# A change to a kernel

A Trainium2 kernel in Tile. Each change is traced through the code before it is run; then its result is given, and at the end why.

## The inputs

From the reference program:

~~~python
D_MODEL = 1024
BATCH = 1
SEQ = 2048
DEPTH = 1
DEC_BATCH = 8
DEC_SEQ = 4
PAST_LEN = 16384
PAGE_SIZE = 128
MIX_WIDTH = D_MODEL
SSM_WIDTH = MIX_WIDTH // 2
SSM_GROUP = 16
SSM_GROUPS = SSM_WIDTH // SSM_GROUP
SSM_STATE = 64
RET_WIDTH = MIX_WIDTH - SSM_WIDTH
RET_HEADS = 4
RET_HEAD_DIM = RET_WIDTH // RET_HEADS
RET_CHUNK = 128
ROPE_BASE = 10000.0
MEM_LEN = 256
MEM_HEADS = 4
MEM_HEAD_DIM = D_MODEL // MEM_HEADS
D_FF = 4 * D_MODEL
PROJ_WIDTH = SSM_WIDTH + 4 * RET_WIDTH
EPS = 1e-6
DT_MIN = 1e-3
DT_MAX = 1e-1
kernel_name = "hymba_s5_retnet_memxattn_step"
F32 = jnp.float32
~~~

The reference program's inputs, by name, type and shape:

~~~text
x_prompt: float32 [1, 2048, 1024]
x_sample: float32 [8, 4, 1024]
mem_prompt: float32 [1, 256, 1024]
state_s5_re: float32 [1, 8, 32, 64]
state_s5_im: float32 [1, 8, 32, 64]
state_ret: float32 [1, 8, 4, 128, 128]
cache_mem_k: float32 [1, 8, 256, 4, 256]
cache_mem_v: float32 [1, 8, 256, 4, 256]
g_mix: float32 [1, 1024]
w_in: float32 [1, 1024, 2560]
lam_re: float32 [1, 32, 64]
lam_im: float32 [1, 32, 64]
log_dt: float32 [1, 32]
b_re: float32 [1, 32, 64, 16]
b_im: float32 [1, 32, 64, 16]
c_re: float32 [1, 32, 16, 64]
c_im: float32 [1, 32, 16, 64]
d_skip: float32 [1, 512]
w_glu: float32 [1, 512, 512]
ret_gn: float32 [1, 512]
w_out: float32 [1, 1024, 1024]
g_xattn: float32 [1, 1024]
g_mem: float32 [1, 1024]
w_mq: float32 [1, 1024, 1024]
w_mk: float32 [1, 1024, 1024]
w_mv: float32 [1, 1024, 1024]
w_mo: float32 [1, 1024, 1024]
g_mlp: float32 [1, 1024]
w_up: float32 [1, 1024, 4096]
w_down: float32 [1, 4096, 1024]
g_final: float32 [1024]
~~~

## The kernel

This version passes the check below. Parts that the changes do not touch are left out, as marked.

~~~python
from collections import deque
from contextlib import ExitStack
import numpy as np
import concourse.bass as bass
import concourse.tile as tile
from concourse import mybir
from concourse._compat import with_exitstack
F32 = mybir.dt.float32
F32R = mybir.dt.float32r
I32 = mybir.dt.int32
AF = mybir.ActivationFunctionType
ALU = mybir.AluOpType
PSUM = bass.MemoryType.PSUM
DRAM = bass.MemoryType.DRAM
P = 128
D = 1024
# ... lines 17 to 20 left out
BT = 512
NBLK = SEQ // BT
SB = 1
TM_ = BT + NS
KT = D // P
HEADS = 4
# ... lines 27 to 36 left out
HQ = TM_ // 2
JOBS = ("A11", "A12", "S2", "S1", "S3", "S4", "A22")
GAMMA = [1.0 - 2.0 ** (-5.0 - h) for h in range(HEADS)]
SET = {"e_v": 0, "e_v1": 2, "e_u": 1, "e_u1": 1, "e_q": 2, "e_q0": 1, "e_k": 1, "e_k0": 0, "e_g": 2, "e_g0": 1,
# ... lines 41 to 44 left out
    "x_qm": 1, "x_pm": 2, "x_qs": 2, "x_vm": 1, "x_p1": 0, "x_p2": 0, "x_t1": 2, "x_t2": 2, "x_t3": 1, "x_sq": 2,
    "x_rq": 1, "x_sr": 2, "lo": 0, "l_mk": 0, "l_mv": 0, "l_wq": 0, "l_wo": 0, "l_q": 0, "l_k": 0, "l_g": 1,
    "l_o": 0, "l_o1": 5, "l_mo": 2, "l_mo1": 1, "l_up": 5, "l_dn": 0, "l_s0": 0, "l_s1": 2, "l_s2": 0, "l_s3": 4,
    "l_gl": 0, "n_cl": 21, "n_fa": 2, "n_u": 4, "n_g": 4, "ml1": 2350, "ml2": -1050, "ld1": -1150, "sc1": -550,
    "sb1": 300, "sb2": 650, "sb3": 200, "sb4": 700, "sb5": -350, "sb7": 150, "sb8": 400, "sg1": 350, "sg2": 300,
    "sw1": 500, "re2": 300, "re3": 400, "re4": -600, "re5": 550, "rs2": 950, "rs3": 100, "rs4": -550, "rs5": 200,
    "lc1": 3100, "kv1": 7400, "at0": -1000, "at1": 0, "at2": 1200, "at3": -1500, "at5": 2050, "sk1": 1700,
# ... lines 52 to 58 stand in the diff
        self.raw = self.hl = self.lo = self.again = self.into = None
        self.tag = tag
        self.keep = False
class Side:
    def __init__(self, gen, wake):
        self.gen, self.wake, self.last, self.done = gen, wake, 0.0, False
class Model:
    RATE = {"V": (65.0, 1.042), "A": (80.0, 0.834), "G": (140.0, 2.11)}
    def __init__(self):
        self.free = dict(V=0.0, A=0.0, G=0.0, SP=0.0, DMA=0.0)
        self.bufs, self.rings, self.last, self.table = {}, {}, 0.0, None
    def name(self, tile, ring, bufs):
        self.bufs[tile.name] = dict(w={}, r={}, prev=None, ring=(self.rings.setdefault(ring, []), bufs))
        return tile
    def where(self, ap):
        dims = [tuple(d) for d in ap.ap]
        p0 = p1 = 0
        lo = ap.offset
        if ap.space != DRAM:
            row, n = dims.pop(0)
            if row:
                p0, lo = divmod(lo, row)
            p1 = p0 + n
        dims = sorted((abs(s), n) for s, n in dims if n > 1)
        w = 1 + sum((n - 1) * s for s, n in dims[:-1])
        s, n = dims[-1] if dims else (1, 1)
        return p0, p1, lo, lo + (n - 1) * s + w, s, w
    @staticmethod
    def meet(x, y):
        if x[1] and (x[1] <= y[0] or y[1] <= x[0]) or x[3] <= y[2] or y[3] <= x[2]:
            return False
        if x[4] == y[4] and x[5] <= x[4] and y[5] <= y[4]:
            d = (y[2] - x[2]) % x[4]
            return d < x[5] or x[4] - d < y[5]
        return True
    def buf(self, ap):
        d = self.bufs.setdefault(ap.name, dict(w={}, r={}, prev=None, ring=None))
        if d["ring"] is not None:
            ring, bufs = d["ring"]
            d["prev"] = ring[-bufs] if len(ring) >= bufs else None
            ring.append(ap.name)
            d["ring"] = None
        return d
    @staticmethod
    def lag(a, b):
        if a == "DMA":
            return 950.0
        if b == "DMA":
            return 1200.0
        if "PE" in (a, b):
            return 0.0 if a == b else 210.0
        return 90.0 if a == "G" else 140.0
    def after(self, eng, outs, ins, look=False):
        t = 0.0
        for ap in ins:
            x = self.where(ap)
            for y, (u, e) in self.buf(ap)["w"].items():
                if u > t - 1000.0 and self.meet(x, y):
                    t = max(t, u + self.lag(e, eng))
        for ap in outs:
            x, d = self.where(ap), self.buf(ap)
            for k in "wr":
                for y, (u, e) in d[k].items():
                    if e != eng and u > t - 1000.0 and self.meet(x, y):
                        t = max(t, u + self.lag(e, eng))
            p = self.bufs.get(d["prev"])
            if p is not None:
                for k in "wr":
                    for u, e in p[k].values():
                        if e != eng:
                            t = max(t, u + self.lag(e, eng))
                if not look:
                    d["prev"] = None
        return t
    def note(self, eng, outs, ins, end):
        for k, aps in (("w", outs), ("r", ins)):
            for ap in aps:
                self.buf(ap)[k][self.where(ap)] = (end, eng)
    def ready(self, *aps):
        return max((u + self.lag(e, "V") for ap in aps for u, e in self.buf(ap)["w"].values()), default=0.0)
    def done(self, eng, name, outs, ins, func=None):
# ... lines 140 to 142 left out
        if name == "dma_start":
            t = self.free["SP"] = max(self.free["SP"] + 60.0, self.after("DMA", outs, ins) - 1200.0)
            t = max(t + 1200.0, self.free["DMA"])
            end = t + 91.0 + 4.0 * n * outs[0].shape[0] / 360.0
            self.free["DMA"] = end
# ... lines 148 to 150 left out
        end = max(self.free[eng], self.after(eng, outs, ins)) + c + r * n
# ... lines 152 to 154 left out
        self.free[eng] = end
        self.last = max(self.last, end)
        self.note(eng, outs, ins, end)
class Engine:
    def __init__(self, model, eng, key):
        self.model, self.eng, self.key = model, eng, key
    def __getattr__(self, name):
        f = getattr(self.eng, name)
        def call(*args, **kw):
            outs = [x for x in ([kw["out"]] if "out" in kw else list(args[:1])) + [kw.get("accum_out")] if x is not None]
            ins = [x for x in list(args[0 if "out" in kw else 1:]) + [v for k, v in kw.items() if k not in ("out", "accum_out")]
                   if isinstance(x, bass.AP)]
            self.model.done(self.key, name, outs, ins, args[2] if name == "activation" else None)
            return f(*args, **kw)
        return call
class Either:
    def __init__(self, model, engines, key):
        self.model, self.engines, self.key = model, engines, key
    def __getattr__(self, name):
        def call(*args, **kw):
            i = SET[self.key]
            if i == 2:
                out = kw["out"] if "out" in kw else args[0]
                ins = [x for x in list(args[1:]) + [kw.get("in0"), kw.get("in1")] if isinstance(x, bass.AP)]
                n = int(np.prod(out.shape[1:]))
                when = []
                for e in self.engines:
                    c, r = Model.RATE[e.key]
                    when.append(max(self.model.free[e.key], self.model.after(e.key, [out], ins, True)) + c + r * n)
                i = int(when[1] < when[0])
            return getattr(self.engines[i], name)(*args, **kw)
        return call
class Pool:
    def __init__(self, model, pool, name):
        self.model, self.pool, self.key = model, pool, name
# ... lines 190 to 195 stand in the diff
    def spawn(self, gen, *aps):
        s = Side(gen, max(self.clock, self.model.ready(*aps)))
        self.sides.append(s)
        return s
    def resume(self, s):
        last, self.model.last = self.model.last, 0.0
        try:
            x = next(s.gen)
            s.last = self.model.last + (SET[x] if isinstance(x, str) else 200)
            if x is None or isinstance(x, str):
                s.wake = max(self.clock, s.last)
            elif isinstance(x, list):
                s.wake = max(self.clock, self.model.ready(*x))
            else:
                s.wake = max(s.wake, self.clock) + x
        except StopIteration:
            s.done = True
# ... lines 213 to 218 stand in the diff
        while True:
            due = [s for s in self.sides if s.wake <= self.clock]
            if not due:
                return
            self.resume(min(due, key=lambda s: s.wake))
    def join(self, s):
        self.until(lambda: s.done)
    def until(self, cond):
        while not cond():
            self.resume(min(self.sides, key=lambda x: x.wake))
    def finish(self, todo):
        for u in todo:
            if u.lo is not None:
                u.lo()
                u.lo = None
    def run(self, main):
        todo, end = deque(), False
        while True:
            while not end and sum(i.src is not None for i in todo) < AHEAD + self.far:
                i = next(main, None)
                if i is None:
                    end = True
                    break
                todo.append(i)
            if not todo:
                break
            units = [i for i in todo if i.src is not None]
            it = todo.popleft()
            if it.src is not None:
                for n, u in enumerate(units[:AHEAD + self.far]):
                    if u.raw is None:
                        u.raw = self.load(u.src, u.into)
                    if n <= AHEAD - it.tight and u.hl is None:
                        u.hl, u.lo = (self.keep if u.keep else self.split)(u.raw, u.eng)
                    if n == 0 and u.lo is not None:
                        u.lo()
                        u.lo = None
                for n, _ in enumerate(it.fn(it.hl)):
                    self.poll()
                    if n == SET[it.tag]:
                        self.finish(todo)
                self.finish(todo)
            elif it.again is not None:
                for _ in it.fn(it.again.hl):
                    self.poll()
            elif it.side is not None:
                self.join(it.side())
            elif it.cond is not None:
# ... lines 267 to 270 left out
        while self.sides:
            self.join(self.sides[0])
@with_exitstack
def tile_decoder_step(ctx: ExitStack, tc: tile.TileContext, ins: dict, outs: dict):
    nc = tc.nc
    model = Model()
    V, A, G, SY = (Engine(model, e, k) for e, k in ((nc.vector, "V"), (nc.scalar, "A"), (nc.gpsimd, "G"), (nc.sync, "SP")))
    T = nc.tensor
    def E(key):
        return Either(model, (V, G), key)
    def lasting(name, **kw):
        return Pool(model, ctx.enter_context(tc.tile_pool(name=name, bufs=1, **kw)), name)
    const, wpool, dram, com, psum = (lasting("const"), lasting("wpool"), lasting("dram", space=DRAM), lasting("com"),
                                     lasting("psum", space=PSUM))
# ... lines 285 to 287 left out
    A.activation(warm, ones, AF.Square)
# ... lines 289 to 291 left out
    def ctile(name, shape, now=False):
# ... lines 293 to 295 left out
        else:
            late.append((t, name))
# ... lines 298 to 312 left out
    V.tensor_scalar(gnh, ret_gn, 0.5, None, op0=ALU.mult)
# ... lines 314 to 316 left out
    cat_d = dram.tile([KT, P, NTOK], F32, tag="cat_d", name="cat_d")
# ... lines 318 to 327 left out
    def dense(name="dn"):
        return psum.tile([P, 512], F32, tag="dn", name=name, bufs=4)
    def aux(name="ax"):
        return psum.tile([P, 512], F32, tag="ra", name=name, bufs=2)
    side, held = ["sa"], {"zps": False}
# ... lines 333 to 335 left out
    def xin():
        return com.tile([P, TM_], F32, tag="x", name="x", bufs=3)
    def act():
        return com.tile([P, 2, TM_], F32R, tag="act", name="act", bufs=NA)
    def zact():
        return com.tile([P, 2, TM_], F32R, tag="z", name="z", bufs=4)
    def load_unit(src, into=None):
        raw = into() if into else wpool.tile([P, 1024], F32, tag="raw", name="raw", bufs=3)
# ... lines 344 to 351 left out
    def split_unit(raw, eng, pool=None, tag="whl", bufs=NW):
# ... lines 353 to 362 left out
    od = Order(model, load_unit, split_unit)
# ... lines 364 to 392 left out
        V.tensor_tensor(out=t, in0=y, in1=y, op=ALU.mult)
        V.scalar_tensor_tensor(out=t, in0=t, scalar=-0.1875, in1=x, op0=ALU.mult, op1=ALU.mult)
        V.scalar_tensor_tensor(out=y, in0=t, scalar=0.5625, in1=y, op0=ALU.add, op1=ALU.mult)
        V.tensor_tensor(out=t, in0=y, in1=y, op=ALU.mult)
        V.scalar_tensor_tensor(out=t, in0=t, scalar=1.0 / 0.140625, in1=x, op0=ALU.mult, op1=ALU.mult)
        V.scalar_tensor_tensor(out=t, in0=t, scalar=-10.0 / 3.0, in1=t, op0=ALU.add, op1=ALU.mult)
        V.scalar_tensor_tensor(out=y, in0=t, scalar=5.0, in1=y, op0=ALU.add, op1=ALU.mult)
# ... lines 400 to 432 left out
    def spread(dst, rs, t, last=None, row=None):
        nt = min(t, BT) // P
        b = aux("sp")
        if row is not None:
            W = [8, 4, P]
# ... lines 438 to 456 left out
    def s5_setup(sp):
# ... lines 458 to 477 left out
        mul, add, sub = ALU.mult, ALU.add, ALU.subtract
# ... lines 479 to 525 left out
        bufs = []
# ... lines 527 to 603 left out
        tt(a, b_, add, out=a)
# ... lines 605 to 706 left out
    def all_tables(jt, fhf, fl, hpi):
        W = [P, 4, 129]
        jb = jt.unsqueeze(1).to_broadcast(W)
        for b in range(4):
            by = lambda f: f[:, 4 * b:4 * b + 4].unsqueeze(2).to_broadcast(W)
# ... lines 712 to 742 left out
    def pt(name, shape, tag, bufs=1, dt=F32):
        return pool[name].tile(list(shape), dt, tag=tag, name=tag, bufs=bufs)
    def call(f):
        return Item(f)
# ... lines 747 to 869 left out
        return com.tile(list(shape), F32, tag=f"xr{i % NX}", name=name)
    def shared_acc():
        return com.tile([P, TM_], F32, tag="acc", name="acc")
    def mk(shape, tag, bufs=1, dt=F32):
# ... lines 874 to 877 left out
    def mb(shape, tag, bufs=1, dt=F32):
# ... lines 879 to 889 left out
    def mix_take(B, k, x, rest=None):
# ... lines 891 to 902 left out
        else:
            sq = mk((P, TM_), "tmp", 3)
# ... lines 905 to 921 left out
    def mix_scale(B):
        t, c0, acc = B["t"], B["c0"], B["acc"]
# ... lines 924 to 943 left out
            raw = wpool.tile([P, 1024], F32, tag="raw", name="raw", bufs=3)
# ... lines 945 to 1069 left out
    def s5_chain(B):
# ... lines 1071 to 1098 left out
        if B["sample"]:
# ... lines 1100 to 1103 left out
            W = [NS, 4, 4, 32]
# ... lines 1105 to 1108 left out
                    V.tensor_tensor(out=ue, in0=B["us"][:, 4 * be:4 * be + 4].unsqueeze(2).to_broadcast(W),
                                    in1=stm.unsqueeze(1).unsqueeze(3).to_broadcast(W), op=ALU.mult)
# ... lines 1111 to 1119 left out
        for be in range(4):
# ... lines 1121 to 1137 left out
        V.tensor_tensor(out=A_, in0=vr, in1=co1, op=ALU.mult)
        V.tensor_tensor(out=B_, in0=vi, in1=si1, op=ALU.mult)
        E("x_s1").tensor_tensor(out=A_, in0=A_, in1=B_, op=ALU.add)
        V.tensor_tensor(out=C_, in0=vr, in1=si1, op=ALU.mult)
        yield "sb1"
        V.tensor_tensor(out=B_, in0=vi, in1=co1, op=ALU.mult)
# ... lines 1144 to 1171 left out
        py = aux2("py")
# ... lines 1173 to 1228 left out
        A.activation(gl, y, AF.Square, scale=4.0)
# ... lines 1230 to 1232 left out
        A.activation(gl, gl, AF.Tanh, scale=4.0 * 0.7978845608028654)
        yield "sg2"
        V.scalar_tensor_tensor(out=gl, in0=gl, scalar=1.0, in1=y, op0=ALU.add, op1=ALU.mult)
# ... lines 1236 to 1282 left out
    def retention(B, h, H, last):
        while any(not s.done for s in last):
# ... lines 1285 to 1297 left out
        V.tensor_tensor(out=scs, in0=psc.rearrange("p (a b) -> p a b", a=4),
                        in1=rmask[:, h, :].unsqueeze(1).to_broadcast([P, 4, P]), op=ALU.mult)
# ... lines 1300 to 1304 left out
        prev = [S[h]] + [Sv[:, c, :] for c in range(3)]
# ... lines 1306 to 1315 left out
        V.scalar_tensor_tensor(out=S[h], in0=prev[3], scalar=gc, in1=pkv[:, cs[3]], op0=ALU.mult, op1=ALU.add)
# ... lines 1317 to 1338 left out
        V.scalar_tensor_tensor(out=sg[:, :BT], in0=pt_, scalar=gnh[:, h:h + 1], in1=gate[:, :BT],
                               op0=ALU.mult, op1=ALU.mult)
# ... lines 1341 to 1411 left out
    def glu_items(B):
        t, c0 = B["t"], B["c0"]
        yield Item(None, side=lambda: B["s5"])
        for u in range(2):
            def done(oo, out, u=u):
# ... lines 1417 to 1422 left out
                th = mk((P, TM_), "tmp", 3)
# ... lines 1424 to 1431 left out
        yield call(lambda: B.__setitem__("glu", True))
    def mixer_items():
        yield opener("mixa")
        yield call(mix_init)
        yield opener("s5s")
        first = list(proj_v(blk[0]))
        def start():
            M["set"] = od.spawn(s5_setup(pool["s5s"]))
            blk[0]["ld"] = od.spawn(first_load(blk[0], first, M["set"]))
            od.resume(blk[0]["ld"])
            blk[0]["ld"].wake = 1e18
        yield call(start)
        for B in blk:
            nxt = blk[B["b"] + 1] if B["b"] + 1 < NBLK else None
            yield from first if B["b"] == 0 else proj_v(B)
            n, m = (HEADS, HEADS) if nxt is not None else (SET["n_u"], SET["n_g"])
            for h in range(HEADS + 1):
                if h == m and B["b"]:
                    yield from glu_items(blk[B["b"] - 1])
                if nxt is None and h >= HEADS - 2:
                    def early(h=h):
                        if h == HEADS - 2:
                            M["ld"] = od.spawn(mem_load())
                        od.resume(M["ld"])
                    yield call(early)
                if h == n:
                    if nxt is not None:
                        yield call(lambda N=nxt: mix_begin(N))
# ... lines 1460 to 1462 left out
            if B["b"] == 0:
# ... lines 1464 to 1466 left out
                yield call(lambda: blk[0].__setitem__("s5", od.spawn(s5_chain(blk[0]), blk[0]["uT"])))
        yield Item(None, side=lambda: rets[-1])
# ... lines 1469 to 1472 left out
        for n, it in enumerate(mem_items()):
            if n > 6 and n % 5 < 2:
                it.into = lambda n=n: more(n % 5)
            if n == 7:
                yield call(lambda: setattr(od, "far", 2 + SET["n_fa"]))
            if n == 28:
                yield call(lambda: setattr(od, "far", 2))
            if n == SET["n_cl"]:
                M["hold"] = True
                yield call(lambda: blk[0].__setitem__("cl", od.spawn(cat_load(blk[0]))))
            yield it
            if n == 27:
                yield call(lambda: M.pop("hold"))
        yield from out_items(blk[0])
        yield call(lambda: od.spawn(late_chain(blk[0])))
        yield from glu_items(blk[-1])
        def finish():
            while od.sides:
                od.join(od.sides[0])
            SY.dma_start(outs["s5s"], blk[SB]["hn"])
# ... lines 1493 to 1496 left out
        yield call(finish)
        yield closer("mixb")
        yield closer("mixa")
    def rk(shape, tag, bufs=1, dt=F32):
        return pt("rest", shape, tag, bufs, dt)
    def actl():
        return rk((P, 2, TM_), "actl", NL, F32R)
    def squares(B, o, t, lo=0):
        x, c = B["x"][o], slice(lo, t)
        if o == 0:
            if lo == 0:
                B["acc"] = shared_acc()
            A.activation(B["acc"][:, c], x[:, c], AF.Square)
        elif lo:
            if o > 1:
                V.tensor_tensor(out=B["acc"][:, c], in0=B["acc"][:, c], in1=B["sq"][:, c], op=ALU.add)
            B["sq"] = rk((P, TM_), "relu", 2)
            A.activation(B["sq"][:, c], x[:, c], AF.Square)
        else:
            sq = rk((P, TM_), "relu", 2) if "rest" in pool else xin()
            A.activation(sq[:, c], x[:, c], AF.Square)
            (V if "tail" in B else E("x_rq")).tensor_tensor(out=B["acc"][:, c], in0=B["acc"][:, c], in1=sq[:, c], op=ALU.add)
    def rest_stats(B, tag, t):
        cols = tok_cols(B["acc"], t)
        if t > BT:
            cols.append((B["acc"][:, BT:t], NS))
        return stats(pool["rest"], B["acc"], cols, tag)
# ... lines 1524 to 1526 left out
    def normed_split(B, o, gain, hs, t):
        hs[o] = a = act() if o < KT - 4 or "rest" not in pool else zact()
# ... lines 1529 to 1531 left out
    def normed(B, o, gain, hs, t):
        B["lo"].append(normed_split(B, o, gain, hs, t))
        squares(B, o, t)
# ... lines 1535 to 1538 left out
    def cat_load(B):
        t, c0 = B["t"], B["c0"]
        B["cats"], cs = [], []
        def dma():
            ci = xin()
            SY.dma_start(ci[:, :t], cat_d[len(cs), :, c0:c0 + t])
            cs.append(ci)
        dma()
        dma()
        for k in range(KT):
            if k == NA - 4 and B["b"] == 0:
# ... lines 1550 to 1555 stand in the diff
            split(a[:, :, :t], cs[k][:, :t])
            B["cats"].append(a)
    def x_load(B, ks):
        for k in ks:
            x = wide(KT * B["b"] + k, (P, TM_), "x")
            SY.dma_start(x[:, :B["t"]], ins["xT"][k, :, B["c0"]:B["c0"] + B["t"]])
            B.setdefault("x", []).append(x)
    def late_norm(B, n=KT):
# ... lines 1564 to 1567 left out
        for j in B["late"][:n]:
            squares(B, j, B["t"])
        del B["late"][:n]
    def late_chain(B):
        while B["late"]:
            late_norm(B, 1)
            yield "lc1"
    def out_items(B):
        B["hs"] = [None] * KT
        B["late"] = late = []
        B["lo"] = []
        yield Item(None, side=lambda: B["cl"])
        if B["b"] == 0:
            yield call(lambda: x_load(B, range(KT)))
        for o in range(KT):
            def done(_, out, o=o):
# ... lines 1584 to 1587 left out
                if B["sample"]:
                    if o == 0:
                        M["xs"] = rk((P, KT, NS), "xs")
                    G.tensor_copy(M["xs"][:, o], B["x"][o][:, BT:TM_])
                if B["more"]:
                    G.tensor_copy(B["x"][o][:, BT:TM_], M["xs"][:, o])
                if o < 2 or KT - 4 <= o < KT - 1 and B["b"] > 0:
                    normed(B, o, g_xat, B["hs"], B["t"])
                else:
                    late.insert(0, o) if o == KT - 1 and B["b"] > 0 else late.append(o)
                if o == KT - 1 and B["b"] > 0:
                    late_norm(B)
            yield fm_item(ins["w_out"][o], one, lambda: B["cats"], B["t"], done, eng=ve("e_o1" if o % 2 else "e_o"), tag="l_o1" if o % 2 else "l_o")
    def score_items(B, h):
        keep = []
        def hold(hl):
            keep.append(hl.rearrange("p s (k m) -> p s k m", k=4))
            yield
        def both(hl):
            ws = keep + [hl.rearrange("p s (k m) -> p s k m", k=4)]
            ks = (0, 1, 4, 5, 6, 7, 2, 3)
            for pair in range(2):
# ... lines 1610 to 1616 left out
                for n, (k, j) in enumerate(order):
                    t = 2 * pair + j
                    for i, (a, b) in enumerate(PASSES):
                        mm(out[j], B["hs"][k][:, a, t * P:(t + 1) * P], ws[k // 4][:, b, k % 4, :],
# ... lines 1621 to 1623 left out
                od.spawn(softmax(B, h, pair, out), *out)
# ... lines 1625 to 1628 left out
    def softmax(B, h, pair, out):
        while "sc" not in B:
            yield 200
        sc, pr = B["sc"], slice(2 * pair, 2 * pair + 2)
        if pair == 0:
            while h and B.get("ad", 0) < h:
                yield 200
            B["p", h] = rk((P, 4, MEM), "p")
            B["pm", h] = [rk((P, 4), x) for x in ("mx", "nb", "sm")]
# ... lines 1638 to 1641 left out
        V.scalar_tensor_tensor(out=nb[:, pr], in0=mx[:, pr], scalar=-1.0, in1=sc[:, pr],
                               op0=ALU.mult, op1=ALU.mult)
# ... lines 1644 to 1656 left out
        for m in range(2):
# ... lines 1658 to 1662 left out
            res.append(a)
# ... lines 1664 to 1666 left out
    def att_scale(B):
        yield SET["at0"]
        rs = rest_stats(B, "nx", B["t"])
        B["sc"] = sc = rk((P, 4), "sc")
        V.tensor_scalar(sc, rs[:, :4], 1.0 / 16.0, None, op0=ALU.mult)
        if B["sample"]:
            M["ssc"] = rk((NS, 1), "ssc")
            V.tensor_scalar(M["ssc"], rs[:NS, 4:5], 1.0 / 16.0, None, op0=ALU.mult)
    def sample_keep(B):
        M["hss"] = t = rk((P, 2, NB, 2, NS), "pmk", 1, F32R)[:, 0]
        for k in range(KT):
            G.tensor_copy(t[:, k], B["hs"][k][:, :, BT:TM_].bitcast(F32))
# ... lines 1679 to 1730 left out
        V.tensor_tensor(out=s1, in0=ps[:NS], in1=s1, op=ALU.add)
# ... lines 1732 to 1740 left out
        V.tensor_tensor(out=q[:, :, :, 1], in0=src, in1=q[:, :, :, 0].bitcast(F32), op=ALU.subtract)
# ... lines 1742 to 1747 left out
        V.tensor_tensor(out=x, in0=pp.rearrange("p (o c) -> p o c", o=4), in1=x, op=ALU.add)
# ... lines 1749 to 1764 left out
        V.tensor_tensor(out=s1, in0=ss[:NS], in1=s1, op=ALU.add)
        mx, sm = rk((NS, 1), "smx"), rk((NS, 1), "ssm")
        V.tensor_reduce(mx, s1, axis=mybir.AxisListType.X, op=ALU.max)
        V.tensor_scalar(mx, mx, sc, -1.0, op0=ALU.mult, op1=ALU.mult)
        A.activation(s1, s1, AF.Exp, bias=mx, scale=sc, accum_out=sm)
        V.reciprocal(sm, sm)
        V.tensor_scalar(s1, s1, sm, None, op0=ALU.mult)
# ... lines 1772 to 1789 left out
        V.tensor_tensor(out=o1, in0=ps[:NS], in1=o1, op=ALU.add)
# ... lines 1791 to 1796 left out
        V.tensor_tensor(out=o[:, :, 1], in0=src, in1=o[:, :, 0].bitcast(F32), op=ALU.subtract)
# ... lines 1798 to 1810 left out
    def mo_last(B, u, ahead):
# ... lines 1812 to 1815 left out
        def both(hl):
            ws = {HEADS - 2: keep, HEADS - 1: several(hl, 4, 2)}
# ... lines 1818 to 1836 left out
    def attention_items(B):
# ... lines 1838 to 1857 left out
        last = [list(mo_last(B, u, ahead)) for u in range(2)]
        for u in range(2):
            yield from last[u]
    def mlp_items(B, nxt):
# ... lines 1862 to 1864 left out
        def mlp_scale():
            yield SET["ms0"]
            rs = rest_stats(B, "nm", t)
            yield "ms1"
            rb = rk((P, TM_), "rb")
            yield from spread(rb, rs, t, 4, rk((P, TM_), "sq"))
# ... lines 1871 to 1873 left out
        def up_items(g):
            a_of[g] = res = []
            for m in range(4):
                def done(_, out):
                    def ev():
                        a = actl()
                        r, r2 = rk((P, TM_), "relu", 2), rk((P, TM_), "sq")
# ... lines 1881 to 1883 left out
                        A.activation(a[:, 0, :t], r[:, :t], AF.Square)
# ... lines 1885 to 1887 left out
                        res.append(a)
                    ev() if "mrb" in B else pend.append(ev)
                yield fm_item(ins["w_up"][4 * g + m], one, lambda: B["hm"], t, done, eng=ve("e_up1" if m % 2 else "e_up"), tag="l_up")
        def down_items(g):
            parts = [(0, BT // 2), (BT // 2, BT)] if g == 7 and B["last"] else [(0, t)]
            kept = {}
            for lo, hi in parts:
                for u in range(4):
                    def done(oo, out, u=u, lo=lo, hi=hi):
                        o = 2 * u + oo
                        add_to(B["x"][o], out)
                        if g == 7:
                            squares(B, o, hi, lo)
# ... lines 1901 to 1909 left out
                if g == 7:
                    def fin(lo=lo, hi=hi):
                        if lo:
                            od.join(B["fin"])
                        B["fin"] = od.spawn(final(B, lo, hi), B["acc"])
                    yield call(fin)
        def hidden(g, c):
            h, ops = t // 2, a_of[g]
            b11, b12, b21, b22 = (c[:, :, i, :h] for i in range(4))
            def sub(out, a, b):
                for k in range(2):
                    G.tensor_tensor(out=out[:, k], in0=a[:, k], in1=b[:, k], op=ALU.subtract)
            def keep(name, src):
                before = divmod(7 * g + JOBS.index(name) - NL, 7)
                while g and B["prog"] < 14 * before[0] + 8 + before[1]:
# ... lines 1925 to 1929 left out
                for k in range(2):
                    G.tensor_tensor(out=a[:, k, 1, :h], in0=src[:, k], in1=a[:, k, 0, :h].bitcast(F32), op=ALU.subtract)
                ops[name] = a
                yield SET["q_h"]
            yield [c]
            t2 = rk((P, 2, HQ), "t2")[:, :, :h]
            yield from keep("A11", b11)
            sub(b11, b12, b11)
            sub(t2, b22, b11)
            yield from keep("A12", b21)
            sub(b21, b21, t2)
            yield from keep("S2", t2)
            sub(b12, b22, b12)
# ... lines 1943 to 1946 left out
        def up_seven(g):
            a_of[g] = {}
            c_of = {}
            for m in range(4):
                def done(_, out, m=m):
                    def ev():
                        if m == 0:
                            c_of[0] = rk((P, 2, 4, HQ), "hc")
                        c = c_of[0]
                        r = rk((P, TM_), "relu", 2)
# ... lines 1957 to 1960 left out
                        for i in range(2):
                            G.tensor_tensor(out=c[:, m // 2, 2 * (m % 2) + i, :t // 2], in0=v[:, i], in1=v[:, i], op=ALU.mult)
                        if m == 3:
                            hid[g] = od.spawn(hidden(g, c))
                    if m == 0 and g:
                        while not hid[g - 1].done:
                            od.resume(hid[g - 1])
                    ev() if "mrb" in B else pend.append(ev)
                yield fm_item(ins["w_up"][4 * g + m], one, lambda: B["hm"], t, done, eng="v2", tag="l_up")
        def seven(g, u, name, st):
            h = t // 2
            def job(w):
                v = w.rearrange("p s (k m c) -> p s k m c", k=2, m=2)
                while name not in a_of[g]:
                    od.resume(hid[g])
                for m in range(2):
                    if name in ("A11", "S1"):
                        st[name, m] = (aux2 if name == "S1" and not held["zps"] else dense)("m7")
                    ps = st["S1" if name in ("S1", "S4") else "A11", m] if name != "A12" else aux("m7")
                    for k in range(2):
                        for i, (a, b) in enumerate(PASSES):
                            mm(ps[:, :h], v[:, a, k, m, :], a_of[g][name][:, k, b, :h],
                               start=(name in ("A11", "A12", "S1") and k + i == 0), stop=(k == 1 and i == 2), skip_group_check=True)
                        yield
                    o = 4 * u + m + (2 if name in ("A22", "S1", "S3") else 0)
# ... lines 1986 to 1997 stand in the diff
                st = {}
                for name in JOBS:
                    src = {"A11": ("w", 0), "A22": ("w", 1), "A12": ("w", 3), "S2": ("s", 0), "S1": ("s", 1),
                           "S3": ("s", 2), "S4": ("s", 3)}[name]
                    jobs.append((seven(g, u, name, st), src + (2 * g + u,)))
            for a, b in zip(jobs[0::2], jobs[1::2]):
                def fn(hl, a=a, b=b):
                    for i, j in enumerate((a, b)):
# ... lines 2006 to 2012 stand in the diff
                if i.src is not None and int((n + 1) * part) == int(n * part):
                    continue
                if B["sample"]:
                    for _ in range(WHEN.count(count[0])):
                        yield from next(smp)
                count[0] += 1
# ... lines 2019 to 2026 stand in the diff
            if g < 7:
                yield from mixed((up_seven if use[g + 1] else up_items)(g + 1))
            if g == 6 and nxt is not None:
                def pre():
                    nxt["cl"] = od.spawn(cat_load(nxt))
                    x_load(nxt, range(NX - KT))
                yield call(pre)
            yield from mixed(down_seven(g), 4.0 / 7.0 + 1e-6) if use[g] else mixed(down_items(g))
# ... lines 2035 to 2038 left out
    def sums():
        for n in range(16):
            for h in (slice(0, 256), slice(256, 512)):
                q = rk((P, 4, 256), "wsum")
                SY.dma_start(q, ins["w_s"][n][:, :, h])
                yield [q]
                yield SET["ws1"]
                for out, a, b, op in ((1, 1, 2, ALU.add), (2, 0, 2, ALU.subtract), (0, 1, 0, ALU.subtract),
                                      (3, 3, 0, ALU.subtract)):
                    G.tensor_tensor(out=q[:, out], in0=q[:, a], in1=q[:, b], op=op)
                    yield SET["ws"]
                yield [q]
                yield SET["ws1"]
                SY.dma_start(s_d[n][:, :, h], q)
                yield SET["ws2"]
            summed.add(n)
    def seven_src(a, b):
        def src(x):
            while x[0] == "s" and x[2] not in summed:
                od.resume(M["sums"])
            return (ins["w_s"] if x[0] == "w" else s_d)[x[2]]
        def get():
            if a[0] == b[0] and a[2] == b[2]:
                return [src(a)[:, a[1]:b[1] + 1:b[1] - a[1]]]
            return [src(x)[:, x[1]].rearrange("p (a b) -> p a b", a=1) for x in (a, b)]
        return get
    def final(B, lo, hi):
        n, c, more, x = hi - lo, slice(lo, min(hi, BT)), hi > BT, B["x"]
        end = B["last"] and hi == BT
        cols = [(B["acc"][:, i:i + P], P) + ((B["sq"][:, i:i + P],) if lo else ())
                for i in range(lo, min(hi, BT), P)]
        if more:
            cols.append((B["acc"][:, BT:hi], NS))
        if not end:
            yield SET["fi0"]
        rs = stats(pool["rest"], B["acc"], cols, "nf")
        if end:
            for o in (2, 5, 7):
                A.activation(x[o][:, lo:hi], x[o][:, lo:hi], AF.Copy, scale=g_fin[:, o:o + 1])
        else:
            yield "fi1"
        rf = rk((P, TM_), "rb")
        ps = yield from spread(rf, rs, n, 4, rk((P, TM_), "sq") if n >= BT else None)
        if not end:
            yield "fi2"
        for i, o in enumerate((0, 2, 1, 3, 5, 4, 6, 7) if end else range(KT)):
            xo = x[o][:, lo:hi]
            if end:
                if o in (2, 5, 7):
                    G.tensor_tensor(out=xo, in0=xo, in1=rf[:, :n], op=ALU.mult)
                else:
                    V.scalar_tensor_tensor(out=xo, in0=xo, scalar=g_fin[:, o:o + 1], in1=ps[:, :n],
                                           op0=ALU.mult, op1=ALU.mult)
            elif o % 3 == 2 or B["last"] and o % 3 == 1:
                A.activation(xo, xo, AF.Copy, scale=g_fin[:, o:o + 1])
                G.tensor_tensor(out=xo, in0=xo, in1=rf[:, :n], op=ALU.mult)
            else:
                V.scalar_tensor_tensor(out=xo, in0=xo, scalar=g_fin[:, o:o + 1], in1=rf[:, :n],
                                       op0=ALU.mult, op1=ALU.mult)
            (A if end and i % 2 else SY).dma_start(outs["yT"][o, :, B["b"] * BT + lo:B["b"] * BT + c.stop], x[o][:, c])
            if more:
                SY.dma_start(outs["yT"][o, :, SEQ:], x[o][:, BT:hi])
            if not end:
                yield 900 if B["last"] else 700
    def rest_items():
        yield opener("rest")
        yield call(lambda: M.__setitem__("sums", od.spawn(sums())))
        yield call(lambda: setattr(od, "keep", lambda raw, eng: split_unit(raw, eng, pool["rest"], "kv", 1)))
        for B in blk:
            nxt = blk[B["b"] + 1] if B["b"] + 1 < NBLK else None
            yield from attention_items(B)
            yield from mlp_items(B, nxt)
            if nxt is not None:
                yield from out_items(nxt)
    def everything():
        yield from mixer_items()
# ... lines 2115 to 2120 stand in the diff
    return np.concatenate([prompt[:n], sample, prompt[n:]], 0)
def _constants():
    f = np.float32
    out = {"ident": np.eye(P, dtype=f)}
    lg = np.log((1.0 - 2.0 ** (-5.0 - np.arange(HEADS))).astype(f)).astype(np.float64)
    i = np.arange(P, dtype=np.float64)
    m = np.zeros((P, HEADS, P))
    for h in range(HEADS):
        m[:, h, :] = np.where(i[:, None] <= i[None, :], np.exp(-(i[:, None] + 1) * lg[h]), 0.0)
# ... lines 2130 to 2139 left out
    for h in range(HEADS):
        ok = (tb[:, None] == tb[None, :]) & (tt[:, None] <= tt[None, :])
        sm[:, h, :] = np.where(ok, np.exp(-(tt[:, None] + 1) * lg[h]), 0.0)
# ... lines 2143 to 2161 left out
def _layout(i):
    a = {k: np.asarray(v) for k, v in i.items()}
# ... lines 2164 to 2166 left out
    out["xT"] = c(x.T).reshape(KT, P, NTOK)
    out["memT"] = c(a["mem_prompt"].reshape(MEM, D).T).reshape(KT, P, MEM)
# ... lines 2169 to 2209 left out
_OUTS = {"yT": (KT, P, NTOK), "mkT": (KT, P, MEM), "mvT": (KT, P, MEM), "s5p": (2, P, 16), "s5s": (P, 2, 16, NB),
         "retP": (HEADS, P, P), "retS": (HEADS, P, NB, P)}
def kernel(**inputs):
    import concourse.bacc as _bacc
    from concourse.bass_utils import run_bass_kernel_spmd as _run
    arrays = {**_layout(inputs), **_constants()}
    nc = _bacc.Bacc("TRN2", target_bir_lowering=False, num_devices=1, dynamic_dma_scratch_size=1024)
    ins = {k: nc.dram_tensor("in_" + k, v.shape, mybir.dt.from_np(v.dtype), kind="ExternalInput").ap()
           for k, v in arrays.items()}
    outs = {k: nc.dram_tensor("out_" + k, s, F32, kind="ExternalOutput").ap() for k, s in _OUTS.items()}
    with tile.TileContext(nc) as tc:
        tile_decoder_step(tc, ins, outs)
    r = _run(nc, [{"in_" + k: v for k, v in arrays.items()}], core_ids=[0])
# ... lines 2223 to 2233 left out
~~~

## The check

Each version is built for the chip and then run in the instruction-level simulator with its race detector on. The run must end, and the outputs must be finite and agree with the reference within bounds. A version can fail by a data race, a semaphore race, a deadlock, NaN or inf, wrong values, a read of memory that it has not written, or a refusal by the build. The simulator fills memory that was never written with NaN and refuses most reads of bytes that still belong to an earlier tile. Tile gives a tile its slot at its first write; tiles of one tag take their slots in the order in which the code first writes them, while other ready work may be reordered; a deadlock over slots is found when the kernel is built. The race detector takes semaphore waits and drains, with what follows from them, as order. Queue order serves between TensorE's matmuls and transposes, except in the row-tile case below; on another engine it does not order a compute instruction's write after an earlier compute instruction's read, whatever the distance. It also counts as data races, when nothing orders them, two engines on one PSUM bank and 32-partition quadrant, reads included; two matmuls from different row tiles of one tiling mode into one bank and quadrant; and two Pool instructions in which different Q7 cores both read or both write the same 16 partitions, the cores being counted from each operand's start partition. A wait on an engine's compute instruction covers its earlier compute instructions. Most reads of SBUF or PSUM bytes last written under another tensor's name are refused, padding included.

## Change 1, to the kernel above

~~~diff
--- before.py
+++ after.py
@@ -52,7 +52,7 @@
     "sr1": -200, "sp1": 1350, "sx1": 2400, "sx2": 50, "so1": 450, "ms0": 700, "ms1": -1200, "fi0": 700, "fi1": 2750,
     "fi2": 3600, "q1": 200, "sa1": -550, "sa2": 400, "st1": 100, "st2": 700, "st3": -350, "st4": 350, "st5": 150,
     "st6": 1000, "st7": -1500, "tb1": -450, "tb2": 450, "tb3": 1450, "tb4": 150,
-    "l_ds": 4, "x_hs": 2, "x_hq": 2, "x_hl": 2, "q_h": 250, "ws": 700, "ws1": 1500, "ws2": 5000}
+    "l_ds": 4, "x_hs": 2, "x_hq": 2, "x_hl": 2, "q_h": 250, "ws": 700, "ws1": 3000, "ws2": 12000, "cl0": 1500, "sq0": 300}
 class Item:
     def __init__(self, fn, src=None, eng=None, side=None, cond=None, tight=False, tag="lo"):
         self.fn, self.src, self.eng, self.side, self.cond, self.tight = fn, src, eng, side, cond, tight
@@ -190,6 +190,7 @@
     def tile(self, shape, dt, tag, name, bufs=1):
         return self.model.name(self.pool.tile(shape, dt, tag=tag, name=name, bufs=bufs), (self.key, tag), bufs)
 class Order:
+    log=[]
     def __init__(self, model, load, split):
         self.clock, self.sides, self.model, self.load, self.split = 0.0, [], model, load, split
         self.far = 2
@@ -213,6 +214,27 @@
             self.sides.remove(s)
         self.model.last = max(last, self.model.last)
     def work(self, out, ins, cost):
+        t=self.model.after('PE',[out],ins,True)
+        idle=max(0,t-self.clock)
+        import re,collections
+        sh=lambda a: re.sub(r"_?\d+$","",a.name)
+        if idle>0:
+            who=[]
+            for ap in ins:
+                x=self.model.where(ap)
+                for y,(u,e) in self.model.buf(ap)["w"].items():
+                    if self.model.meet(x,y): who.append((u+self.model.lag(e,"PE"),"w",sh(ap),e))
+            x,d=self.model.where(out),self.model.buf(out)
+            for k in "wr":
+                for y,(u,e) in d[k].items():
+                    if e!="PE" and self.model.meet(x,y): who.append((u+self.model.lag(e,"PE"),k,sh(out),e))
+            p=self.model.bufs.get(d["prev"])
+            if p is not None:
+                for k in "wr":
+                    for u,e in p[k].values():
+                        if e!="PE": who.append((u+self.model.lag(e,"PE"),"prev"+k,d["prev"],e))
+            w=max(who,default=(0,"?","?","?"))
+            Order.log.append((self.clock/1000,idle/1000,sh(out))+w[1:])
         self.clock = max(self.clock, self.model.after("PE", [out], ins)) + cost
         self.model.note("PE", [out], ins, self.clock)
     def poll(self):
@@ -1550,6 +1572,8 @@
                 while "hold" in M:
                     yield 500
             yield [cs[k]]
+            if B["b"] > SB + 1:
+                yield SET["cl0"]
             if k + 2 < KT:
                 dma()
             a = act()
@@ -1986,12 +2010,32 @@
                     lo = h if name in ("S2", "S4", "S1", "S3") else 0
                     V.tensor_tensor(out=B["x"][o][:, lo:lo + h], in0=ps[:, :h], in1=B["x"][o][:, lo:lo + h], op=ALU.add)
                     if name == "A22" and g == 7:
-                        if B["last"] and u:
-                            B["tail"] = True
-                        squares(B, o - 2, t)
-                        squares(B, o, t)
+                        B["sqs"].extend((o - 2, o))
+                        if o == 2:
+                            B["acc"] = shared_acc()
+                            B["ssq"] = od.spawn(squares_chain(B))
                 B["prog"] = 14 * g + 7 * u + JOBS.index(name) + 1
             return job
+        def squares_chain(B):
+            for k in range(KT):
+                while len(B["sqs"]) <= k:
+                    yield 300
+                x = B["x"][B["sqs"][k]]
+                yield [x]
+                if k == 0:
+                    A.activation(B["acc"][:, :t], x[:, :t], AF.Square)
+                    continue
+                sq = rk((P, TM_), "relu", 2)
+                A.activation(sq[:, :t], x[:, :t], AF.Square)
+                yield [sq, B["acc"]]
+                (V if B["last"] and k > 3 else G).tensor_tensor(out=B["acc"][:, :t], in0=B["acc"][:, :t], in1=sq[:, :t], op=ALU.add)
+                yield SET["sq0"]
+            B["sqd"] = True
+        def final_seven(B):
+            while "sqd" not in B:
+                yield 200
+            yield [B["acc"]]
+            yield from final(B, 0, t)
         def down_seven(g):
             jobs = []
             for u in range(2):
@@ -2006,7 +2050,7 @@
                         yield from j[0](hl[:, :, 512 * i:512 * i + 512])
                 yield Item(fn, seven_src(a[1], b[1]), "v2", tag="l_ds")
             if g == 7:
-                yield call(lambda: B.__setitem__("fin", od.spawn(final(B, 0, t), B["acc"])))
+                yield call(lambda: B.__setitem__("fin", od.spawn(final_seven(B))))
         def mixed(items, part=1.0):
             for n, i in enumerate(items):
                 yield i
@@ -2019,8 +2063,8 @@
         count, smp = [0], sample_items()
         yield call(lambda: B.__setitem__("ms", od.spawn(mlp_scale(), B["acc"])))
         hid = {}
-        B["prog"] = 0
-        use = [B["b"] > 0] * 8
+        B["prog"], B["sqs"] = 0, []
+        use = [B["b"] > SB] * 8
         yield from (up_seven if use[0] else up_items)(0)
         yield Item(None, side=lambda: B["ms"])
         for g in range(8):
@@ -2115,6 +2159,18 @@
         yield from rest_items()
     with tc.manual_schedule():
         od.run(everything())
+        import collections,re
+        print('clock',od.clock,'idle',sum(x[1] for x in Order.log),{k:round(v) for k,v in model.free.items()})
+        c=collections.Counter()
+        for x in Order.log:
+            c[(int(x[0]//100)*100,)]+=x[1]
+        print('by 100us',{k[0]:round(v,1) for k,v in c.items()})
+        c=collections.Counter()
+        for x in Order.log:
+            if 1.0<=x[0]<3000.0: c[(x[2],x[3],re.sub(r"_?\d+$","",x[4]),x[5])]+=x[1]
+        for k,v in c.most_common(25): print(k,round(v,1))
+        for x in Order.log:
+            if 1.0<=x[0]<3000.0 and x[1]>1.5 and 1.0>0: print(round(x[0],1),round(x[1],2),*x[2:])
         pool.pop("rest_cm").__exit__(None, None, None)
 def _columns(prompt, sample):
     n = (SB + 1) * BT
~~~

### Trace

1. The hunks in order.
- `SET`: `ws1`, `ws2` grow; `cl0` = 1500 and `sq0` = 300 are new.
- `Order.log` list, and a logging block in `work`; both are Python only.
- `cat_load`: an extra `yield SET["cl0"]` when `B["b"] > SB + 1`, so in block 3 only (NBLK = 2048/512 = 4, SB = 1).
- `seven`: two synchronous `squares` calls and `B["tail"]` go; `B["sqs"]` is extended, and at `o == 2` a `shared_acc()` and a side `squares_chain` start. Tags: `acc` (one slot), `relu` (two slots).
- `down_seven`: `fin` becomes `final_seven`.
- `mlp_items`: `use` becomes `B["b"] > SB`, so block 1 takes `up_items`/`down_items`; `B["sqs"] = []`.
- Prints after `od.run`.

2. Does the log in `work` disturb the model? It calls `after('PE',[out],ins,True)`. With `look` true, `d["prev"]` is kept, so the real call below still sees it. `buf` registers a tile in its ring once, since `d["ring"]` becomes None, and the real call would register the same operands. `who` holds a float and three strings, so `max` compares legally; `bufs.get(None)` gives None. A log record has 3 + 3 entries and the prints index up to `x[5]`. The late `c`, `k`, `v`, `x` become locals of the outer function after every generator has ended; only `pool.pop` follows. No instruction is added, and this closes.

3. `cat_load` for block 3: the wait lies after `yield [cs[k]]` and before `dma()`. For k = 0, `cs` holds two tiles of tag `x` (three slots); the third is asked for at k = 0 and the fourth at k = 1, after `split` of `cs[0]` was issued. A longer sleep leaves the order inside the generator alone. `pre` spawns it at g == 6, before `down_seven(6)`, and `out_items` starts with `side=lambda: B["cl"]`, which joins it, so unread cats are not possible. This closes.

4. The sums: `seven_src` runs `while x[0] == "s" and x[2] not in summed: od.resume(M["sums"])`. Slower `ws` waits only change when the side wakes by itself; a need forces it. First need is now in block 2, later than before. Tag `wsum` is written, read by the DMA, and reallocated inside one generator in order. Closed.

5. Block 1 on the plain path. `mixed(down_seven(g), 4.0 / 7.0 + 1e-6)` counted 4 of 7 weight items: int((n+1)·part) grows at n = 1, 3, 5, 6. `down_items` yields 4 for its four `u` with one part, and at g == 7 both yield one extra call. `up_seven` and `up_items` both give 4. So `count[0]` passes through the same values, and `WHEN` hands out the sample items at the same counts. Does the sample work lose an item? No.

6. Slots on that path. `up_items` takes 4 `actl` per g; block 0 already runs this code, with the same hold of group g while g+1 is built. The change to seven now happens from block 1 to block 2: `keep` does not wait for g = 0, but all `down_items(7)` of block 1 is issued before `up_seven(0)` of block 2, because the generator is sequential. `hid` is fresh per call. `B["prog"]` is read only in `keep`. What tags the sample items share with `relu` or `sq` stands in lines left out.

7. Is `t` legal there? `down_items` with `B["last"]` false has `parts` = `[(0, t)]`, `lo` = 0, so `squares` takes its first and last branches and `final(B, 0, t)` is the same call as before. `use` stays uniform per block, so `a_of[g]` has the type its reader expects: a list for `down_items`, a dict for `seven`.

8. `squares_chain` by hand. For A22, o = 4u + m + 2: u = 0 gives 2, 3; u = 1 gives 6, 7. `sqs` grows as 0,2 | 1,3 | 4,6 | 5,7: eight entries, matching `range(KT)`. JOBS ends with A22, and the add into `x[o]` stands just above the extend, so all adds into x[o-2] and x[o] precede the squares, as with the removed calls. k = 0 writes all of `acc[:, :t]` on ScalarE; k = 1..7 write `sq` then add. Every byte read is written first under its own name. All operands are SBUF, so GpSimd is legal. The in-place add is one Pool instruction with the same partitions per core; the cross-engine order comes from tile dependencies.

9. `relu` has two slots. `sq` is written, then the side sleeps before the add reads it. Could two other `relu` tiles be first written in that gap? `up_seven(7)` was issued during g == 6; the sample block no longer uses seven; the next block's `squares(B, 1, ...)` comes after its second out item. At most one foreign tile is plausible in a gap, and the gap is about one add (140 + 2.11·512 ≈ 1220 ns). It closes on the model's timing.

10. `acc` has one slot, and this is the sharp place. Block 3's `normed(B, 0, ...)` calls `shared_acc()` and writes it. If block 2's chain or `stats` then still has accesses to issue, the old tile's release may wait on later code: a possible deadlock. Let T be the end of the last A22 matmul. The first add of u = 1 goes out near T + 1.0 us, the next ones about 1.35 us apart, the last near T + 5.05. `sqd` follows at about T + 5.35, `acc` is ready near T + 6.4, and after `fi0` = 700 `stats` is issued near T + 7.1. Block 3's first out item has roughly 24 matmuls of 512 columns, about 5.2 us warm by the Trainium skill's TensorE page, plus whatever lines 1584–1587 and 2035–2038 add.

11. Correction of weight for step 10: the removed form had nearly the same schedule. `"x_rq": 1` put the adds on GpSimd, so `acc` was ready near T + 6.0, and `spawn(final, B["acc"])` plus 700 issued `stats` near T + 6.7. The new form is later by about 0.4 us. The last adds precede `stats`. Whether 0.4 us more fits cannot be read from the printed lines. This stays open as a narrow risk.

12. The last block: `V if B["last"] and k > 3` replaces what `tail` did; no next `acc` follows. `final_seven` reads `B["acc"]` after `sqd`, and `final` rewrites x only after every square was issued. `while self.sides` joins all. `final_seven` is spawned without aps, so `ready()` gives its default 0.0. No cycle is seen, since the chain needs only entries already appended by the time `down_seven(7)` ends.

13. Weighing: no data path is wrong, and the unordered-access question is left to tile dependencies. The riskiest new access is the late `stats` read of the single `acc` slot against block 3's first `squares`; a failure there would be a deadlock at build. The shift is small against the replaced schedule, and the `while "sqd" not in B` line keeps `stats` behind all adds. The forecast is a pass, with deadlock as the main alternative.

Verdict before the run: it passes the check (chance of passing: 72 in 100).

### Result

The version deadlocked.

~~~text
DeadlockException: Deadlock detected!
Tile raw_23393 (needed by I-23394, InstDMACopy from kernel.py::168) is waiting for a slot of tag 'raw' (without tag= or offset=, a tile's tag is its name) of pool 'wpool' (bufs=3); all of that tag's slots are held by raw_23257, raw_23300, raw_23341.
Tile acc_23294 (needed by I-23295, InstActivation from kernel.py::168) is waiting for a slot of tag 'acc' (without tag= or offset=, a tile's tag is its name) of pool 'com' (bufs=1); all of that tag's slots are held by acc_23109.
If the tiles on a line above must be live at the same time, raise bufs= for their tag or give some of them another tag.
  line 2276, in kernel: with tile.TileContext(nc) as tc:
~~~

## Trying a fix

Step 10 found this fault. `acc_23294`, first written by the activation I-23295, waits for the one slot that `acc_23109` holds; `raw_23393` queues behind it. Likely these are blocks 3 and 2. The queued squares outlasted the first out item, so old `stats` must be issued first there.

~~~diff
--- before.py
+++ after.py
@@ -1616,4 +1616,10 @@
                 if B["more"]:
                     G.tensor_copy(B["x"][o][:, BT:TM_], M["xs"][:, o])
+                if o == 0 and B["b"] > 0:
+                    prev = blk[B["b"] - 1]
+                    while "ssq" in prev and not prev["ssq"].done:
+                        od.resume(prev["ssq"])
+                    while "stat" not in prev:
+                        od.resume(prev["fin"])
                 if o < 2 or KT - 4 <= o < KT - 1 and B["b"] > 0:
                     normed(B, o, g_xat, B["hs"], B["t"])
@@ -2117,4 +2123,5 @@
             yield SET["fi0"]
         rs = stats(pool["rest"], B["acc"], cols, "nf")
+        B["stat"] = True
         if end:
             for o in (2, 5, 7):
~~~

Before the next block takes `acc`, the squares side is driven to its end and `final` past `stats`, so every access to the old tile precedes the new tile's first write. Both loops end, since all eight entries are appended and `fin` is spawned. The rest of `final` keeps its own waits. The new risk is that `x` or PSUM slots, handled in left-out lines, depend on `final` being earlier; the old schedule was close, so a pass is favoured. Chance of passing: 70 in 100.

The patched version passed the check.

The run confirms that the missing order lay before the next block's first write of `acc`; the patched version was not run on a chip. The patch cures the fault by issuing the old squares and `stats` first. It gives up letting them drift past that point, and keeps `final`'s later yields. That "The queued squares outlasted the first out item" is a guess: the message does not tell them from a late `stats`. The two loops were not tested apart. The message names no block either, and the loop on `"stat"` stands before the first write of `acc` in every block after block 0, so that the tiles belong to blocks 3 and 2 stays an inference.

## Why change 1 failed

The rule comes from the code and the message. `acc` has one slot and `tc.manual_schedule()` fixes each engine's order, so no access to the old tile may be issued, or depend on work issued, behind the new tile's first write on the same engine, or that write waits for work that stands behind it.

Before the change the jobs issued every square and add themselves, which is a real order. Only `stats` ran on modelled time plus `fi0`. The change moved the squares and adds onto side wakes too, and no printed line made the next out item wait for these sides.

On a chip. The build stops while the instructions are being ordered, so no program exists and nothing reaches a chip.

The trace in hindsight. Step 10 found the right place and hazard; step 11 kept it open only as a narrow risk, and step 13 forecast a pass over it. Step 10's own figures put `stats` near T + 7.1 us against about 5.2 us for the first out item (24 × 215.7 ns = 5.18). Step 11 rightly said that the printed lines do not show whether 0.4 us more fits, but its claim that the removed form had nearly the same schedule is false. That form issued every square and add inside the jobs, by about T, while step 10 puts the last add of the new form near T + 5.05 us; the 0.4 us compares only the `stats` times.

Step 13 named `while "sqd" not in B` as the line that keeps `stats` behind all adds. It does that, but it does not put the squares, the adds or `stats` ahead of the next `shared_acc()`. The failing version shows no join of `ssq` or `fin` between `down_seven(7)` and `out_items(nxt)` (lines 2035 to 2038 are left out there).

Step 9 likewise closed `relu` on modelled timing; the patched version drives the chain to its end before the next block's first `squares`.

To carry over. When accesses to a tile with one slot move from synchronous issue into timed side generators, look for a join that puts the last of them before the code that first writes the tag's next tile. A wait between the sides themselves does not give that order.
